# A change to a kernel

A Trainium2 kernel in raw Bass. Each change is traced through the code before it is run; then its result is given, and at the end why.

## The inputs

From the reference program:

~~~python
D_MODEL = 1024
BATCH = 1
SEQ = 256
DEPTH = 2
MEM_TOKENS = 256
HEAD_DIM = 64
MIX_WIDTH = D_MODEL
MEM_HEADS = 4
MEM_WIDTH = MEM_HEADS * HEAD_DIM
MAIN_WIDTH = MIX_WIDTH - MEM_WIDTH
S5_GROUP_DIM = 16
S5_GROUPS = MAIN_WIDTH // S5_GROUP_DIM
S5_STATE = 64
S5_DT_MIN = 0.001
S5_DT_MAX = 0.1
MOBA_HEADS = MAIN_WIDTH // HEAD_DIM
MOBA_KV_HEADS = 4
MOBA_GROUP = MOBA_HEADS // MOBA_KV_HEADS
KV_WIDTH = MOBA_KV_HEADS * HEAD_DIM
MOBA_BLOCK = 256
MOBA_TOP_BLOCKS = 3
MOBA_Q_CHUNK = 16
D_FF_DENSE = 256 * ((8 * D_MODEL // 3 + 255) // 256)
N_EXPERTS = 8
TOP_K = 2
D_FF_EXPERT = 7 * D_MODEL // 2
N_A_LAYERS = DEPTH // 2
RMS_EPS = 1e-6
NEG_INF = -1e30
kernel_name = "yoco_s5_moba_mem_moe_trunk"
~~~

The reference program's inputs, by name, type and shape:

~~~text
x: float32 [1, 256, 1024]
mem: float32 [1, 256, 1024]
l0_mix_norm: float32 [1024]
l0_w_in: float32 [1024, 1024]
l0_s5_lam_re: float32 [48, 64]
l0_s5_lam_im: float32 [48, 64]
l0_s5_log_dt: float32 [48]
l0_s5_b_re: float32 [48, 64, 16]
l0_s5_b_im: float32 [48, 64, 16]
l0_s5_c_re: float32 [48, 16, 64]
l0_s5_c_im: float32 [48, 16, 64]
l0_s5_d: float32 [768]
l0_s5_w_glu: float32 [768, 768]
l0_s5_b_glu: float32 [768]
l0_mem_norm: float32 [1024]
l0_w_mem_k: float32 [1024, 256]
l0_w_mem_v: float32 [1024, 256]
l0_mem_q_gain: float32 [64]
l0_mem_k_gain: float32 [64]
l0_w_out: float32 [1024, 1024]
l0_ffn_norm: float32 [1024]
l0_ffn_w_gate: float32 [1024, 2816]
l0_ffn_w_up: float32 [1024, 2816]
l0_ffn_w_down: float32 [2816, 1024]
kv_norm: float32 [1024]
kv_w_k: float32 [1024, 256]
kv_w_v: float32 [1024, 256]
kv_k_gain: float32 [64]
l1_mix_norm: float32 [1024]
l1_w_in: float32 [1024, 1024]
l1_moba_q_gain: float32 [64]
l1_mem_norm: float32 [1024]
l1_w_mem_k: float32 [1024, 256]
l1_w_mem_v: float32 [1024, 256]
l1_mem_q_gain: float32 [64]
l1_mem_k_gain: float32 [64]
l1_w_out: float32 [1024, 1024]
l1_ffn_norm: float32 [1024]
l1_moe_router: float32 [1024, 8]
l1_moe_w_gate: float32 [8, 1024, 3584]
l1_moe_w_up: float32 [8, 1024, 3584]
l1_moe_w_down: float32 [8, 3584, 1024]
~~~

## The kernel

This version passes the check below. Parts that the changes do not touch are left out, as marked.

~~~python
import math
import numpy as np
import concourse.bass as bass
from concourse import mybir
from contextlib import ExitStack
P = 128
T = 256
TM = T // P
D = 1024
KT = D // P
HD = 64
GROUPS, GDIM, NSTATE = 48, 16, 64
# ... lines 13 to 15 left out
CHUNKS = T // STEPS
NE, FFE = 8, 3584
CAP = 128
# ... lines 19 to 23 left out
SLOT = 4096
NSLOT = 7
PART = SLOT // 4
# ... lines 27 to 29 left out
G_MIX0, G_MEM0, G_FFN0, G_KV, G_MIX1, G_MEM1, G_FFN1, G_BGLU = (8 * n for n in range(8))
G_ROWS = 8 * 7 + 6
def trunk(nc, w, out):
    fp, f32r, i32 = mybir.dt.float32, mybir.dt.float32r, mybir.dt.int32
    ALU, ACT, AX = mybir.AluOpType, mybir.ActivationFunctionType, mybir.AxisListType
    ctx = ExitStack()
    with ctx:
        ctx.enter_context(nc.allow_non_contiguous_dma(reason="short head gain vectors"))
        sems = {}
        def S(name):
            if name not in sems:
                sems[name] = ctx.enter_context(nc.semaphore(name))
            return sems[name]
# ... lines 43 to 45 left out
        PS = [ctx.enter_context(nc.psum_tensor(f"bank{b}", [P, 512], fp)) for b in range(8)]
        def at(off, *shape, rows=P, row0=0):
            n = int(np.prod(shape))
            assert off >= RING_END or off + n <= RING_END
            v = ring[row0:row0 + rows, off:off + n] if off < RING_END else work[row0:row0 + rows, off - RING_END:off - RING_END + n]
            if len(shape) == 2:
                v = v.rearrange("p (a b) -> p a b", a=shape[0])
            if len(shape) == 3:
                v = v.rearrange("p (a b c) -> p a b c", a=shape[0], b=shape[1])
            return v
# ... lines 56 to 68 left out
        HT = at(HT0, KT, T)
        CT0 = 34816
        CT = at(CT0, KT, T)
        A0, B0, C0 = 36864, 43008, 49152
# ... lines 73 to 79 left out
        gT = take_c(G_ROWS)
# ... lines 81 to 95 left out
        GWC, GC = take_c(TM, 1), take_c(1)
# ... lines 97 to 104 left out
        VX = at(CT0, 2, PAIRS, CHUNKS)
# ... lines 106 to 124 left out
        zr, zi, er, kk, rr, sn, cs = (tr(P, rows=PAIRS) for _ in range(7))
        fr, fi, t0, t1, t2 = (tr(P, rows=PAIRS) for _ in range(5))
# ... lines 127 to 130 left out
        assert 3000 + 1024 <= SLOT
        MEMR = at(CT0, TM, D)
        MT = [at(12288, KT, T), at(14336, KT, T)]
        MKR = [at(8192 + 3000, TM, 256), at(C0 + 4 * T, TM, 256)]
        sqk = at(KX + 1536, 512)
        PB0, PT0, QT0 = at(HS0, 4, 2 * T), at(A0, 4, 2 * T), at(KX, 4, T, rows=HD)
        SIG = at(A0 + 4608, 2, T)
# ... lines 138 to 143 stand in the diff
        HID0 = at(B0 + 5120, 4, T)
        PT1, KVR, VKV, kTkv = at(A0, 4, 2 * T), at(A0 + 2048, TM, 256), at(A0 + 2560, TM, 256), at(A0 + 3072, 4, T)
        TRI, ONES = at(A0 + 4096, P), at(A0 + 4224, P)
        MSK = at(A0 + 5120, P)
        IDB, MSKB = (nc.alloc_sbuf_tensor_at(n_, [P, P], mybir.dt.bfloat16, offset=BASE + 4 * (A0 + o_))
                     for n_, o_ in (("ident_b", 5248), ("mask_b", 5312)))
        QT1, PB1 = at(B0, 8, T), at(B0 + 4096, 4, 2 * T)
        sq1 = at(B0 + 2048, D)
        HI = hi_lo("w_hi", HT0, NH, HALF)
        LO = [hi_lo(f"w_lo{n}", n * SLOT, SLOT) for n in range(NSLOT)]
        XG = hi_lo("xg_hl", C0, 2, KT, CAP)
        AT0 = hi_lo("at0_hl", C0 + 2 * KT * CAP, 2, 4, CAP)
        mo0 = HT0 + NH * HALF
        mo = cut(mo0, B0 + 6144)
# ... lines 158 to 160 left out
        YRHL = hi_lo("yr_hl", mo0 + TM * CAP + 512, 2, D)
        PICKTR = hi_lo("pick_t", mo0 + TM * CAP + 512 + 2 * D, T)
        AT1 = hi_lo("at1_hl", mo0 + 3072, 2, 4, CAP)
        LG, SEL, RNK, EX, POS0 = (mo(TM, NE) for _ in range(5))
# ... lines 165 to 168 left out
        def q_scale(tag, h):
            return hrs[:, 16:24].rearrange("p (m h) -> p m h", m=TM)[:, :, h] if tag == "m0" else \
# ... lines 171 to 180 left out
        def cols(name, n0, n, kt=KT):
            return [(lambda s: s[:, 0:kt * n].rearrange("p (k n) -> p k n", k=kt),
                     w[name][:, n0:n0 + n].rearrange("(k p) n -> p k n", p=P))]
        def kv_pair(a, b):
            return [(lambda s: s[:, 0:2048].rearrange("p (k n) -> p k n", k=KT), w[a].rearrange("(k p) n -> p k n", p=P)),
                    (lambda s: s[:, 2048:4096].rearrange("p (k n) -> p k n", k=KT), w[b].rearrange("(k p) n -> p k n", p=P))]
        def rows_of(name, r0, r):
            return [(lambda s: s[:, 0:r // P * D].rearrange("p (k n) -> p k n", n=D),
                     w[name][r0:r0 + r, :].rearrange("(k p) n -> p k n", p=P))]
        FCH = [512] * 5 + [256]
# ... lines 191 to 197 stand in the diff
                stream.append((f"u{c}", cols("l0_ffn_w_up", 512 * c, FCH[c])))
# ... lines 199 to 206 stand in the diff
            return n % 2 if n < 6 else (n - 4) % NSLOT
        filled, need = [0] * NSLOT, []
        for n, (_, dmas) in enumerate(stream):
            filled[slot_of(n)] += 16 * len(dmas)
            need.append(filled[slot_of(n)])
# ... lines 212 to 217 left out
        full = [S(f"slot_full{s}") for s in range(NSLOT)]
        def e_slot(q):
            return slot_of(NA + q)
# ... lines 221 to 223 left out
        bank_full = [S(f"bank_full{b}") for b in range(8)]
        bank_free = [S(f"bank_free{b}") for b in range(8)]
        uses, units = [0] * 8, {}
# ... lines 227 to 242 left out
        def unit(pe, key, b, turn=None):
            n = uses[b]
            uses[b] += 1
            units[key] = (b, n)
            if turn is not None:
                pe.wait_ge(bank_free[b], turn.value(n, PER[b]))
            elif n:
                pe.wait_ge(bank_free[b], n)
            return PS[b]
        def ready(ins, key):
            ins.then_inc(bank_full[units[key][0]], 1)
        def got(eng, key, turn=None):
            b, n = units[key]
            eng.wait_ge(bank_full[b], n + 1 if turn is None else turn.value(n + 1, PER[b]))
            return PS[b]
        def free(ins, key):
            ins.then_inc(bank_free[units[key][0]], 1)
        def read_out(eng, key, turn=None):
            b, n = units[key]
            eng.wait_ge(bank_free[b], n + 1 if turn is None else turn.value(n + 1, PER[b]))
# ... lines 263 to 267 left out
        GT_AT = 2 * items.index(("g", 3))
        XG_AT = 2 * items.index(("d", NC_E - 2)) + 1
        LEAD = NH - 1
        def part_free(eng, n, turn, key):
            if n in ends_bank:
                kind, c = ends_bank[n]
                got(eng, (key, "y", 1) if kind == "d" else (key, "gu", c, "gu".index(kind)), turn)
            else:
                eng.wait_ge(S("part_used"), turn.count("part_used", sum(r not in ends_bank for r in range(n + 1))))
        fparts, f_last = [], {}
        for name in NAMES:
            if name[0] in "gud" and name[1:].isdigit():
                c = int(name[1:])
                for j in range(KT * FCH[c] // PART):
                    fparts.append((name[0], c, j))
                f_last[name] = len(fparts) - 1
        f_bank = {f_last[f"u{c}"]: ("h", c, FCH[c] // P - 1) for c in range(len(FCH))}
        f_bank[f_last[f"d{len(FCH) - 1}"]] = ("ffn", 3)
        def f_free(eng, n):
            if n in f_bank:
                got(eng, f_bank[n])
# ... lines 289 to 294 stand in the diff
            mm = nc.tensor.matmul
            st = [0]
            def item(name):
# ... lines 298 to 305 stand in the diff
                pe.wait_ge(bank_free[b], uses[b])
                for _ in range(n):
                    mm(PS[b][:, 0:P], lhsT=ident, rhs=ident, start=True, stop=True)
# ... lines 309 to 311 left out
            for q in range(4):
                p = unit(pe, ("xT0", q), q)
# ... lines 314 to 316 left out
                ready(last, ("xT0", q))
            pe.wait_ge(S("ld_gains"), 16 * 8)
            p = unit(pe, "gT", 4)
            ready(transpose(p[:, 0:G_ROWS], grow, G_ROWS), "gT")
            def proj_half(name, src, tag, h, banks, cols=None, between=None):
                s = item(name)
                for m in range(TM):
                    if between and m == 1:
                        between()
                    p = unit(pe, (tag, h, m), banks[2 * h + m])
                    for k in range(KT):
                        if cols and m == 0 and k % 2 == 0:
                            read_out(pe, (cols, k // 2))
                        last = mm(p[:, :], lhsT=src[:, k, m * P:(m + 1) * P], rhs=s[:, k * 512:(k + 1) * 512],
                                  start=(k == 0), stop=(k == KT - 1))
                    ready(last, (tag, h, m))
                item_done[name] = units[(tag, h, TM - 1)]
# ... lines 334 to 361 left out
            def proj_kv(name, src, tag, banks):
                s = item(name)
                for m in range(TM):
                    p = unit(pe, (tag, m), banks[m])
                    for h in range(2):
                        for k in range(KT):
                            last = mm(p[:, h * 256:(h + 1) * 256], lhsT=src[:, k, m * P:(m + 1) * P],
                                      rhs=s[:, h * 2048 + k * 256:h * 2048 + (k + 1) * 256],
                                      start=(k == 0 and h == 0), stop=(k == KT - 1), skip_group_check=True)
                    ready(last, (tag, m))
                item_done[name] = units[(tag, TM - 1)]
# ... lines 373 to 395 left out
            for j in range(PAIRS):
                for ri in range(2):
                    b, c0 = (vb[ri], j * CHUNKS) if j < 16 else (vb[2], (ri * 8 + j - 16) * CHUNKS)
# ... lines 399 to 436 left out
            def attention(tag, heads, masked, pbuf, pt_sb, banks):
                LB, PB = banks
                ng = len(heads) // 2
                def logits(n):
# ... lines 441 to 447 left out
                    for m in range(TM):
                        for a in range(2):
                            _, q, k, _, _ = heads[2 * n + a]
# ... lines 451 to 467 left out
                def outs(n):
# ... lines 469 to 471 left out
                    for kt_ in range(TM):
                        for a in range(2):
                            m0 = P if kt_ and masked(2 * n + a) else 0
# ... lines 475 to 479 left out
            lg, fl, ou, ng = attention("m0", M0_HEADS, lambda h: False, PB0, PT0, ((0, 1, 2, 3), (6, 7)))
# ... lines 481 to 500 left out
            for n in range(3):
                p = unit(pe, ("yT", n), 6 + n % 2)
                for k in range(STEPS):
                    last = transpose(p[:, k * 64:(k + 1) * 64], Ysb[:, k, n * P:(n + 1) * P], 64)
                ready(last, ("yT", n))
# ... lines 506 to 508 left out
            sa = item("glua")
            sb_ = item("glub")
            for n in range(6):
                s, n0, wn = (sa, n * P, 512) if n < 4 else (sb_, (n - 4) * P, 256)
                p = unit(pe, ("glu", n), 4 + n % 4)
                for k in range(6):
                    last = mm(p[:, 0:T], lhsT=s[:, k * wn + n0:k * wn + n0 + P], rhs=GT6[:, k], start=(k == 0), stop=(k == 5))
                ready(last, ("glu", n))
                if n < 2:
                    lg(n)
# ... lines 519 to 541 stand in the diff
                    src = HS
                    pe.wait_ge(S("rows_" + tag), TM)
                for key in parts:
                    read_out(pe, key)
                for q in range(4):
                    p = unit(pe, ("T" + tag, q), q)
# ... lines 548 to 550 left out
                                             src[:, m, k * P:(k + 1) * P])
                    ready(last, ("T" + tag, q))
            idle_products(5, 24)
            rows_to_cols("f0")
# ... lines 555 to 564 stand in the diff
                if kind == "g" and j == 0:
                    hp = [unit(pe, ("h", c, f), f) for f in range(nf)]
                if kind == "d" and j == 0:
                    pe.wait_ge(S("hid_lo"), c + 1)
                    if c == 0:
                        acc = [unit(pe, ("ffn", b), 4 + b) for b in range(4)]
                pe.wait_ge(S("f_lo"), n + 1)
                hl = FPART[:, n % NFP, 0], FPART[:, n % NFP, 1]
                if kind == "d":
                    for m in range(TM):
                        for b in range(2):
                            end = c == len(FCH) - 1 and j == nf - 1
                            last = three(acc[2 * b + m][:, :], [HIDHL[:, c % 2, x, j, m * P:(m + 1) * P] for x in range(2)],
                                         [w_[:, b * 512:(b + 1) * 512] for w_ in hl], c == 0 and j == 0, end)
                            if end:
                                ready(last, ("ffn", 2 * b + m))
                else:
                    h, kpp = "gu".index(kind), PART // FCH[c]
                    for kk_ in range(kpp):
                        k = j * kpp + kk_
                        for f in range(nf):
                            o = kk_ * FCH[c] + f * P
                            last = three(hp[f][:, h * T:(h + 1) * T], [w_[:, o:o + P] for w_ in hl],
                                         [HTHL[:, x, k] for x in range(2)], h == 0 and k == 0, k == KT - 1,
                                         skip_group_check=True)
                            if h == 1 and k == KT - 1:
                                ready(last, ("h", c, f))
# ... lines 592 to 601 stand in the diff
                for m in range(TM):
# ... lines 603 to 615 stand in the diff
                for b in range(2):
                    p = unit(pe, ("q1T", 2 * h + b), banks[b])
                    for i in range(2):
# ... lines 619 to 621 left out
                    ready(last, ("q1T", 2 * h + b))
            lg, fl, ou, ng = attention("a1", A1_HEADS, lambda h: h < 12, PB1, PT1, ((0, 1, 2, 3), (6, 7, 4, 5)))
            win1b(0)
# ... lines 625 to 631 left out
            win1b(1)
            for m in range(TM):
                read_out(pe, ("mkT", 1, m))
            for n in range(ng):
                fl(n)
                if n == 2:
                    for b in range(2, 4):
                        read_out(pe, ("q1T", b))
                if n + 2 < ng:
                    lg(n + 2)
# ... lines 642 to 650 stand in the diff
            for q in range(4):
                read_out(pe, ("Tf1", q))
            pe.wait_ge(S("ld_router"), 16)
            p = unit(pe, "router", 4)
            for m in range(TM):
                for k in range(KT):
                    last = mm(p[:, m * NE:(m + 1) * NE], lhsT=HT[:, k, m * P:(m + 1) * P], rhs=ROUT[:, k],
                              start=(k == 0), stop=(k == KT - 1), skip_group_check=True)
            ready(last, "router")
# ... lines 660 to 662 left out
            p = unit(pe, "place", 5)
            for col, terms in ((0, ((TRI, 0),)), (1, ((ONES, 0), (TRI, 1))), (2, ((ONES, 0), (ONES, 1)))):
                for q, (mat, m) in enumerate(terms):
                    last = mm(p[:, col * NE:(col + 1) * NE], lhsT=mat, rhs=SEL[:, m],
                              start=(q == 0), stop=(q == len(terms) - 1), skip_group_check=True)
            ready(last, "place")
# ... lines 669 to 765 left out
            with pe.If(over > 0):
                pe.wait_ge(S("gate_zero"), 1)
                passes("over", NE, PASSES * NE)
# ... lines 769 to 779 stand in the diff
                for dst, src in stream[n][1]:
                    sp.dma_start(dst(at(slot_of(n) * SLOT, SLOT)), src).then_inc(full[slot_of(n)], 16)
            for m in range(TM):
                sp.dma_start(XS[:, m], w["x"][0, m * P:(m + 1) * P, :]).then_inc(S(f"ld_x{m}"), 16)
            def load(dst, src, sem):
                sp.dma_start(dst, src).then_inc(S(sem), 16)
            for n in range(NA):
                s = slot_of(n)
                prev = [q for q in range(n) if slot_of(q) == s]
                if NAMES[n] == "glub":
                    sp.wait_ge(S("kst_d"), 1)
                    sp.wait_ge(S("tm_zero"), 1)
                    Kr, row = Kst.rearrange("p k j o -> p (k j o)"), PAIRS * GDIM
                    for k in range(STEPS):
                        for g2 in range(2):
                            sp.dma_start(Tm[k * GDIM:(k + 1) * GDIM, g2, k * row:STEPS * row],
                                         Kr[g2 * GDIM:(g2 + 1) * GDIM, 0:(STEPS - k) * row]).then_inc(S("tm"), 16)
                if prev:
                    used(prev[-1])
# ... lines 799 to 806 left out
                if n == 1:
                    for m in range(TM):
                        sp.dma_start(MEMR[:, m], w["mem"][0, m * P:(m + 1) * P, :]).then_inc(S(f"ld_mem{m}"), 16)
# ... lines 810 to 822 left out
                if NAMES[n] == "memkv1":
# ... lines 824 to 826 left out
                    for s in range(STEPS):
                        for m in range(TM):
                            sp.dma_start(U4[m * 16:(m + 1) * 16, s], HS[s:P:STEPS, m, 0:MAIN]).then_inc(S(f"u_step{s}"), 16)
            def load_expert(e, q):
                kind, c = items[q]
                slot = at(e_slot(q) * SLOT, SLOT)
                if kind == "d":
                    src = w["l1_moe_w_down"][bass.ds(e, 1), c * 512:(c + 1) * 512, :].rearrange("e (k p) n -> p (e k) n", p=P)
                    sp.dma_start(slot.rearrange("p (k n) -> p k n", n=D), src).then_inc(full[e_slot(q)], 16)
                else:
                    src = w["l1_moe_w_gate" if kind == "g" else "l1_moe_w_up"][bass.ds(e, 1), :, c * 512:(c + 1) * 512] \
                        .rearrange("e (k p) n -> p (e k) n", p=P)
                    sp.dma_start(slot.rearrange("p (k n) -> p k n", n=512), src).then_inc(full[e_slot(q)], 16)
# ... lines 840 to 857 left out
            sp.wait_ge(S("flag"), 1)
# ... lines 859 to 864 left out
            with sp.If(over > 0):
                first_items(Turn(NE - 1, 0), NE - 1, EARLY, NSLOT, "main")
                passes("over", NE, PASSES * NE)
                sp.wait_ge(S("x_final"), 1)
                sp.dma_start(out[0].rearrange("(m p) n -> p m n", p=P), XS).then_inc(S("stored_over"), 16)
                sp.wait_ge(S("stored_over"), 16)
            sp.wait_ge(S("stored"), 64)
        @block.gpsimd
        def _(pool):
            g = nc.gpsimd
            n_chain = [0]
            def link(ins):
                n_chain[0] += 1
                ins.then_inc(S("pool_chain"), 1)
                pool.wait_ge(S("pool_chain"), n_chain[0])
# ... lines 880 to 885 left out
            def root(tag, n, src, dst, width):
                pool.wait_ge(S("ss_" + tag), n)
                link(g.tensor_scalar(src, src, 1.0 / width, EPS, ALU.mult, ALU.add))
                g.tensor_tensor(dst, src, mh[:, 0:src.shape[-1]], ALU.pow).then_inc(S("rs_" + tag), 1)
# ... lines 890 to 895 left out
            def complex_sums(dst, tag, n0, ops):
                for n in range(PAIRS // 2):
                    pool.wait_ge(S("prods"), 4 * (n0 + n + 1))
                    b = (n0 + n) % 2
                    for ri in range(2):
                        last = g.tensor_tensor(dst[:, ri, 2 * n:2 * n + 2], prod[:, b, 2 * ri].rearrange("p (j c) -> p j c", j=2),
# ... lines 902 to 904 left out
            complex_sums(Wt, "w", 0, (ALU.subtract, ALU.add))
# ... lines 906 to 911 left out
            complex_sums(CA, "ca", 12, (ALU.add, ALU.subtract))
# ... lines 913 to 916 left out
            got(pool, ("V", 2))
            g.memset(Tm, 0.0).then_inc(S("tm_zero"), 1)
            for jq in range(6):
# ... lines 920 to 925 stand in the diff
            link(g.memset(TRI, 1.0))
            g.memset(ONES, 1.0).then_inc(S("tri"), 1)
            link(g.memset(MSK, 0.0))
            g.affine_select(out=TRI, in_=TRI, compare_op=ALU.is_gt, fill=0.0, base=0,
                            pattern=[[1, P]], channel_multiplier=-1).then_inc(S("tri"), 1)
            g.affine_select(out=MSK, in_=MSK, compare_op=ALU.is_ge, fill=NEG, base=0,
                            pattern=[[-1, P]], channel_multiplier=1).then_inc(S("tri"), 1)
# ... lines 933 to 941 stand in the diff
            ac = nc.scalar.activation
            def load(dst, src, sem):
                act.dma_start(dst, src).then_inc(S(sem), 16)
# ... lines 945 to 947 left out
            for r, name in ((G_MIX0, "l0_mix_norm"), (G_MEM0, "l0_mem_norm"), (G_FFN0, "l0_ffn_norm"), (G_KV, "kv_norm"),
                            (G_MIX1, "l1_mix_norm"), (G_MEM1, "l1_mem_norm"), (G_FFN1, "l1_ffn_norm")):
# ... lines 950 to 957 left out
            def scale_rows(src, tag, col, done):
                act.wait_ge(S("rs_" + tag), 1)
                for m in range(TM):
                    ac(HS[:, m], src[:, m], ACT.Copy, scale=rs[:, col + m:col + m + 1]).then_inc(S(done), 1)
# ... lines 962 to 1001 left out
            for s in range(0, STEPS, 2):
                act.wait_ge(S(f"u_step{s}"), 32)
                ac(U5[:, :, s * GDIM:(s + 1) * GDIM], U4[:, s].rearrange("p (g i) -> p g i", i=GDIM), ACT.Copy).then_inc(S("u5_act"), 1)
# ... lines 1005 to 1012 left out
            for n in range(3):
                p = got(act, ("V", n))
                dst, src = (VX[:, n, 0:16], p[:, :].rearrange("p (j c) -> p j c", c=CHUNKS)) if n < 2 else \
                    (VX[:, :, 16:24], p[:, :].rearrange("p (r j c) -> p r j c", r=2, c=CHUNKS))
                free(ac(dst, src, ACT.Copy), ("V", n))
            for jq in range(6):
                p = got(act, ("K", jq))
                free(ac(Kst[:, :, jq * 4:jq * 4 + 4], p[0:32, :].rearrange("p (a k o) -> p k a o", a=4, k=STEPS), ACT.Copy), ("K", jq))
            act.wait_ge(S("gp"), 3)
            def mem_keys_out(l):
                for m in range(TM):
                    got(act, ("mkT", l, m))
                for m in range(TM):
                    p = got(act, ("mkT", l, m))
                    if l:
                        cp = ac(kT1[:, :, m * P:(m + 1) * P], p[:, 0:2 * P].rearrange("p (h t) -> p h t", h=2), ACT.Copy,
                                scale=gp[:, 1:2])
                    else:
                        cp = ac(kT0[:, :, m * P:(m + 1) * P], p[0:HD, :].rearrange("p (h t) -> p h t", h=4), ACT.Copy,
                                scale=gp[0:HD, 0:1])
                    free(cp, ("mkT", l, m))
            mem_keys_out(0)
            for m in range(TM):
                p = got(act, ("q0T", m))
                free(ac(QT0[:, :, m * P:(m + 1) * P], p[0:HD, :].rearrange("p (h t) -> p h t", h=4), ACT.Copy), ("q0T", m))
            act.wait_ge(S("scan"), 1)
            act.wait_ge(S("xbd_zero"), 1)
# ... lines 1040 to 1045 stand in the diff
                    p = PS_OF(tag, n, a)
                    for m in range(TM):
                        nk = P * (m + 1) if masked(2 * n + a) else T
                        c = 2 * a + m
                        last = ac(pbuf[:, (n % 2) * 2 + a, m * T:m * T + nk], p[:, m * T:m * T + nk], ACT.Exp,
                                  bias=snm[:, n % 2, c:c + 1], scale=q_scale(tag, heads[2 * n + a][0])[:, m:m + 1], accum_out=ssum[:, n % 2, c:c + 1])
                    free(last, (tag, "L", n, a))
            def PS_OF(tag, n, a):
                return PS[units[(tag, "L", n, a)][0]]
            def pt_out(tag, n, pt, masked):
                for a in range(2):
# ... lines 1057 to 1059 left out
                    free(ac(d[:, 0:nk], p[:, 0:nk], ACT.Copy), (tag, "PT", n, a))
            kv_out("mkv1", 0, lambda m: mkrow(1, m), lambda m: vM[1][:, m])
            for n in range(1, 6, 2):
                p = got(act, ("Y", n))
                free(ac(Ysb[:, :, n * 64:(n + 1) * 64].rearrange("p k (a o) -> p k a o", a=4),
                        p[0:64, :].rearrange("p (a k o) -> p k a o", a=4, k=STEPS), ACT.Copy), ("Y", n))
            for n in range(3):
# ... lines 1067 to 1070 left out
                free(last, ("yT", n))
            for n in range(6):
                if n == 2:
                    for i in range(2):
                        softmax("m0", i, PB0, lambda h: False, M0_HEADS)
                if n >= 2:
# ... lines 1077 to 1084 stand in the diff
            def norm(tag, col, parts, rows=True):
                for key in parts:
                    read_out(act, key)
# ... lines 1088 to 1092 left out
            def f_hi(n):
                kind, c, j = fparts[n]
                it = NAMES.index(f"{kind}{c}")
                if j == 0:
                    act.wait_ge(full[slot_of(it)], need[it])
                if n >= NFP:
                    f_free(act, n - NFP)
                ac(FPART[:, n % NFP, 0], at(slot_of(it) * SLOT + j * PART, PART), ACT.Copy).then_inc(S("f_hi"), 1)
            act.wait_ge(S("ct0"), 6)
            for n in range(2):
                got(act, ("m0", "O", n))
            for n in range(NFP):
                f_hi(n)
            norm("f0", 0, [("wout0", h, m) for h in range(2) for m in range(TM)])
            for q in range(4):
                p = got(act, ("Tf0", q))
                for a in range(2):
                    k = 2 * q + a
                    last = ac(HTHL[:, 0, k], p[:, a * T:(a + 1) * T], ACT.Copy, scale=gT[:, G_FFN0 + k:G_FFN0 + k + 1])
                last.then_inc(S("ht_hi"), 1)
            for n in range(NFP, len(fparts) + NFP):
# ... lines 1114 to 1120 left out
                if n - NFP in f_bank and fparts[n - NFP][0] == "u":
                    c = fparts[n - NFP][1]
                    nf = FCH[c] // P
                    for f in range(nf):
# ... lines 1125 to 1133 stand in the diff
            def q_pairs_out(b):
                p = got(act, ("q1T", b))
                free(ac(QT1[:, 2 * b:2 * b + 2], p[:, :].rearrange("p (h t) -> p h t", h=2), ACT.Copy), ("q1T", b))
# ... lines 1137 to 1139 left out
            for i in range(2):
                cp = ac(kTkv[half(i), i:4:2], p[half(i), :].rearrange("p (h t) -> p h t", h=2), ACT.Copy,
                        scale=gp[half(i), 2:3])
            free(cp, "kvT")
            win1_out(1, 0)
            q_pairs_out(1)
            ng = len(A1_HEADS) // 2
            for n in range(2):
                softmax("a1", n, PB1, lambda h: h < 12, A1_HEADS)
            win1_out(1, 1)
            for n in range(ng):
                pt_out("a1", n, PT1, lambda h: h < 12)
# ... lines 1152 to 1158 left out
            def hi(n, q_turn):
                q, j = n // 2, n % 2
                if j == 0:
                    act.wait_ge(full[e_slot(q)], q_turn.weights(e_need(q)))
                ac(w_hi(n), at(e_slot(q) * SLOT + j * HALF, HALF), ACT.Copy).then_inc(S("hi"), 1)
# ... lines 1164 to 1174 left out
            def expert(turn, key):
                later = Turn(turn.i + 1, turn.start)
                for s in range(NPT):
# ... lines 1178 to 1185 left out
                    if k in FLIP_AT:
                        p = got(act, (key, "aT", FLIP_AT[k]), turn)
                        ac(AT[FLIP_AT[k] % 2][:, 0].rearrange("p f t -> p (f t)"), p[:, 0:4 * CAP], ACT.Copy).then_inc(S("hi_small"), 1)
# ... lines 1189 to 1194 left out
                    if k == NPT - 1:
                        read_out(act, (key, "gt"), turn)
                        for b in range(2):
                            p = got(act, (key, "y", b), turn)
                            ac(YRHL[0:CAP, 0, b * 512:(b + 1) * 512], p[0:CAP, :], ACT.Copy,
                               scale=GC[0:CAP]).then_inc(S("yr_hi"), 1)
# ... lines 1201 to 1214 left out
        def _(dve):
            v = nc.vector
            n_chain = [0]
            def link(ins):
                n_chain[0] += 1
                ins.then_inc(S("dve_chain"), 1)
                dve.wait_ge(S("dve_chain"), n_chain[0])
                return ins
            tt, tsc = v.tensor_tensor, v.tensor_scalar
# ... lines 1224 to 1245 left out
            tsc(t0, rr, -1.0, None, ALU.mult).then_inc(S("ang"), 1)
            dve.wait_ge(S("ang"), 1)
            link(tt(t0, t0, rr, ALU.max))
            tsc(kk, t0, -1.0, math.pi / 2, ALU.mult, ALU.add).then_inc(S("ang"), 1)
# ... lines 1250 to 1283 left out
            tsc(t0[0:1, 0:1], t0[0:1, 0:1], 1.0, None, ALU.mult).then_inc(S("s5_cm"), 1)
            tsc(t1[0:1, 0:1], t1[0:1, 0:1], 1.0, None, ALU.mult).then_inc(S("s5_pw"), 1)
# ... lines 1286 to 1302 left out
            def head_norm(rows, nh, tag, c0, sq, done):
# ... lines 1304 to 1309 left out
                v.tensor_reduce(out=hss[:, c0:c0 + nh], in_=sqv[:, 0:nh], axis=AX.X, op=ALU.add).then_inc(S("ss_" + tag), 1)
# ... lines 1311 to 1343 left out
            for n, (a, b) in enumerate(((hg[:, 0:1], hg[:, 1:2]), (hg[:, 2:3], hg[:, 3:4]), (hg[:, 4:5], hgk))):
                tsc(gp[:, n:n + 1], a, b, SCALE, ALU.mult, ALU.mult).then_inc(S("gp"), 1)
# ... lines 1346 to 1374 left out
            def normalise(tag, n, pbuf, masked):
                for a in range(2):
                    read_out(dve, (tag, "L", n, a))
                    link(v.reciprocal(srec[:, n % 2, 2 * a:2 * a + 2], ssum[:, n % 2, 2 * a:2 * a + 2]))
                    for m in range(TM):
                        nk = P * (m + 1) if masked(2 * n + a) else T
# ... lines 1381 to 1386 stand in the diff
            no = lambda h: False
            for n in range(0, 6, 2):
                p = got(dve, ("Y", n))
                free(v.tensor_copy(Ysb[:, :, n * 64:(n + 1) * 64].rearrange("p k (a o) -> p k a o", a=4),
# ... lines 1391 to 1394 left out
            for n in range(6):
                if n == 2:
                    dve.wait_ge(S("rs_q0"), 1)
                    maxima("m0", 0, no, M0_HEADS)
                    maxima("m0", 1, no, M0_HEADS)
                    normalise("m0", 0, PB0, no)
# ... lines 1401 to 1408 stand in the diff
                    x = XS[:, m, h * 512:(h + 1) * 512]
                    free(tt(x, x, p[:, :], ALU.add), key)
            def cols_out(tag, outs):
                for q in (0, 2):
                    p = got(dve, ("T" + tag, q))
                    for dst, row in outs:
                        for a in range(2):
                            k = 2 * q + a
                            last = tsc(dst[:, k], p[:, a * T:(a + 1) * T], gT[:, row + k:row + k + 1], None, ALU.mult)
                    free(last, ("T" + tag, q))
            def f_lo(n):
                kind, c, j = fparts[n]
                it = NAMES.index(f"{kind}{c}")
                dve.wait_ge(S("f_hi"), n + 1)
                tt(FPART[:, n % NFP, 1], at(slot_of(it) * SLOT + j * PART, PART), FPART[:, n % NFP, 0].bitcast(fp),
                   ALU.subtract).then_inc(S("f_lo"), 1)
            for n in range(NFP):
                f_lo(n)
            residual([(h, m, ("wout0", h, m)) for h in range(2) for m in range(TM)])
            for q in range(4):
                dve.wait_ge(S("ht_hi"), q + 1)
                p = PS[units[("Tf0", q)][0]]
                for a in range(2):
                    k = 2 * q + a
                    last = v.scalar_tensor_tensor(HTHL[:, 1, k], p[:, a * T:(a + 1) * T], gT[:, G_FFN0 + k:G_FFN0 + k + 1],
                                                  HTHL[:, 0, k].bitcast(fp), ALU.mult, ALU.subtract)
                free(last, ("Tf0", q))
            n_sg = 0
            for n in range(NFP, len(fparts) + NFP):
                if n < len(fparts):
                    f_lo(n)
                if n - NFP + 1 in f_bank and n - NFP + 1 < len(fparts) and fparts[n - NFP + 1][0] == "u":
# ... lines 1441 to 1443 left out
                    for f in range(FCH[c] // P):
                        n_sg += 1
                        dve.wait_ge(S("sg0"), n_sg)
                        free(tt(HID0[:, f], SG0[:, f], PS[units[("h", c, f)][0]][:, T:2 * T], ALU.mult), ("h", c, f))
                if n - NFP in f_bank and fparts[n - NFP][0] == "u":
                    c = fparts[n - NFP][1]
                    nf = FCH[c] // P
                    dve.wait_ge(S("hid_hi"), c + 1)
# ... lines 1452 to 1461 stand in the diff
                          sq1[:, m * 512:(m + 1) * 512], None)
            def q_pairs_out(b):
                p = got(dve, ("q1T", b))
                free(v.tensor_copy(QT1[:, 2 * b:2 * b + 2], p[:, :].rearrange("p (h t) -> p h t", h=2)), ("q1T", b))
# ... lines 1466 to 1474 left out
            ng = len(A1_HEADS) // 2
            for n in range(2):
                maxima("a1", n, ca, A1_HEADS)
            for n in range(2):
                normalise("a1", n, PB1, ca)
            for n in range(ng):
# ... lines 1481 to 1501 left out
            def lo(turn, n):
                q, j = n // 2, n % 2
                dve.wait_ge(S("hi"), turn.count("hi", n + 1))
                tt(LO[e_slot(q)][:, j * HALF:(j + 1) * HALF], at(e_slot(q) * SLOT + j * HALF, HALF), w_hi(n).bitcast(fp),
                   ALU.subtract).then_inc(S("lo"), 1)
# ... lines 1507 to 1522 left out
            tsc(SEL, RNK, 1.5, None, ALU.is_lt).then_inc(S("sel"), 1)
            link(v.tensor_reduce(out=vt[:, 0:2], in_=LG, axis=AX.X, op=ALU.max))
            tt(LG, LG, vt[:, 0:2].unsqueeze(2).to_broadcast([P, TM, NE]), ALU.subtract).then_inc(S("rt_d"), 1)
# ... lines 1526 to 1541 left out
            tsc(flag, vt[:, 6:7], CAP + 0.5, None, ALU.is_gt).then_inc(S("flag"), 1)
# ... lines 1543 to 1632 left out
~~~

## The check

Each version is built for the chip and then run in the instruction-level simulator with its race detector on. The run must end, and the outputs must be finite and agree with the reference within bounds. A version can fail by a data race, a semaphore race, a deadlock, NaN or inf, wrong values, a read of memory that it has not written, or a refusal by the build. The simulator fills memory that was never written with NaN and refuses most reads of bytes that still belong to an earlier tile.

## Change 1, to the kernel above

~~~diff
--- before.py
+++ after.py
@@ -138,6 +138,8 @@
         def hi_lo(name, off, *shape):
             return nc.alloc_sbuf_tensor_at(name, [P, *shape], f32r, offset=BASE + 4 * off)
         HTHL = hi_lo("ht_hl", HT0, 2, KT, T)
+        CTH0 = hi_lo("ct_hi", B0, KT, T)
+        HTLO1 = hi_lo("ht_lo", A0, KT, T)
         FPART = hi_lo("fpart_hl", A0, NFP, 2, PART)
         HIDHL = hi_lo("hid_hl", B0, 2, 2, 4, T)
         SG0 = at(B0 + 4096, 4, T)
@@ -191,7 +193,8 @@
         stream = [("win0a", cols("l0_w_in", 0, 512)), ("win0b", cols("l0_w_in", 512, 512)),
                   ("memkv0", kv_pair("l0_w_mem_k", "l0_w_mem_v")), ("memkv1", kv_pair("l1_w_mem_k", "l1_w_mem_v")),
                   ("glua", cols("l0_s5_w_glu", 0, 512, 6)), ("glub", cols("l0_s5_w_glu", 512, 256, 6)),
-                  ("wout0a", cols("l0_w_out", 0, 512)), ("wout0b", cols("l0_w_out", 512, 512))]
+                  ("wout0a", cols("l0_w_out", 0, 512)), ("wout0a_hi", []),
+                  ("wout0b", cols("l0_w_out", 512, 512)), ("wout0b_hi", [])]
         for c in range(len(FCH) + 1):
             if c < len(FCH):
                 stream.append((f"g{c}", cols("l0_ffn_w_gate", 512 * c, FCH[c])))
@@ -199,8 +202,10 @@
             if c >= 1:
                 stream.append((f"d{c - 1}", rows_of("l0_ffn_w_down", 512 * (c - 1), FCH[c - 1])))
         stream += [("kv", kv_pair("kv_w_k", "kv_w_v")),
-                   ("win1a", cols("l1_w_in", 0, 512)), ("win1b", cols("l1_w_in", 512, 512)),
-                   ("wout1a", cols("l1_w_out", 0, 512)), ("wout1b", cols("l1_w_out", 512, 512))]
+                   ("win1a", cols("l1_w_in", 0, 512)), ("win1a_hi", []),
+                   ("win1b", cols("l1_w_in", 512, 512)), ("win1b_hi", []),
+                   ("wout1a", cols("l1_w_out", 0, 512)), ("wout1a_hi", []),
+                   ("wout1b", cols("l1_w_out", 512, 512)), ("wout1b_hi", [])]
         NA = len(stream)
         NAMES = [n for n, _ in stream]
         def slot_of(n):
@@ -289,6 +294,25 @@
             else:
                 eng.wait_ge(S("f_used"), sum(r not in f_bank for r in range(n + 1)))
         item_done = {}
+        def consumed(eng, n):
+            if NAMES[n] in f_last:
+                f_free(eng, f_last[NAMES[n]])
+            else:
+                b, use = item_done[NAMES[n]]
+                eng.wait_ge(bank_full[b], use + 1)
+        def weight_halves(name):
+            n = NAMES.index(name)
+            return LO[slot_of(n + 1)], LO[slot_of(n)]
+        def weight_part(name, c0, n):
+            i = NAMES.index(name)
+            return (LO[slot_of(i + 1)][:, c0:c0 + n], LO[slot_of(i)][:, c0:c0 + n],
+                    at(slot_of(i) * SLOT + c0, n))
+        def weights_there(eng, name):
+            i = NAMES.index(name)
+            eng.wait_ge(full[slot_of(i)], need[i])
+            prev = [q for q in range(i + 1) if slot_of(q) == slot_of(i + 1)]
+            if prev:
+                consumed(eng, prev[-1])
         block = ctx.enter_context(nc.Block())
         @block.tensor
         def _(pe):
@@ -298,8 +322,28 @@
                 n = st[0]
                 assert NAMES[n] == name, (NAMES[n], name)
                 st[0] += 1
+                if NAMES[st[0]] == name + "_hi":
+                    st[0] += 1
                 pe.wait_ge(full[slot_of(n)], need[n])
                 return at(slot_of(n) * SLOT, SLOT)
+            def three(p, xs, ws, start, stop, **kw):
+                for q, (a, b) in enumerate(((0, 0), (1, 0), (0, 1))):
+                    last = mm(p, lhsT=xs[a], rhs=ws[b], start=start and q == 0, stop=stop and q == 2, **kw)
+                return last
+            def wide(name, tag, h, m, bank, xs, stage, ahead=None):
+                if m == 0:
+                    item(name)
+                ws = weight_halves(name)
+                p = unit(pe, (tag, h, m), bank)
+                for k in range(KT):
+                    if ahead and h == 0 and m == 0:
+                        ahead(k)
+                    if m == 0 and k % 2 == 0:
+                        pe.wait_ge(S(stage + "_lo"), 4 * h + k // 2 + 1)
+                    last = three(p[:, :], [x[:, k, m * P:(m + 1) * P] for x in xs], [w_[:, k * 512:(k + 1) * 512] for w_ in ws],
+                                 k == 0, k == KT - 1)
+                ready(last, (tag, h, m))
+                item_done[name] = item_done[name + "_hi"] = units[(tag, h, m)]
             def transpose(o, i, rows=P):
                 return nc.tensor.transpose(o, i, ident[0:rows, 0:rows])
             def idle_products(b, n):
@@ -519,23 +563,19 @@
                 if n == 3 or n == 5:
                     item_done["glua" if n == 3 else "glub"] = units[("glu", n)]
             fl(0)
-            ou(0)
-            fl(1)
-            ou(1)
-            def proj_out(names, tag, banks):
-                for h, name in enumerate(names):
-                    s = item(name)
-                    for m in range(TM):
-                        p = unit(pe, (tag, h, m), banks[2 * h + m])
-                        for k in range(KT):
-                            last = mm(p[:, :], lhsT=CT[:, k, m * P:(m + 1) * P], rhs=s[:, k * 512:(k + 1) * 512],
-                                      start=(k == 0), stop=(k == KT - 1))
-                        ready(last, (tag, h, m))
-                    item_done[name] = units[(tag, h, TM - 1)]
-            pe.wait_ge(S("ct0"), 6)
-            for n in range(2):
-                read_out(pe, ("m0", "O", n))
-            proj_out(("wout0a", "wout0b"), "wout0", (0, 1, 2, 3))
+            def state_space_and_memory(k):
+                if k == 3:
+                    ou(0)
+                    fl(1)
+                if k == 6:
+                    ou(1)
+                if k < 6:
+                    pe.wait_ge(S("ct0_lo"), k + 1)
+                else:
+                    pe.wait_ge(S("m0_ct"), k - 5)
+            for h, name in enumerate(("wout0a", "wout0b")):
+                for m in range(TM):
+                    wide(name, "wout0", h, m, 2 * h + m, (CTH0, HTHL[:, 1]), "wout0", state_space_and_memory)
             mem_keys(1, (6, 7))
             def rows_to_cols(tag, src=None, parts=()):
                 if src is None:
@@ -555,10 +595,6 @@
             idle_products(5, 7)
             for q in range(4):
                 read_out(pe, ("Tf0", q))
-            def three(p, xs, ws, start, stop, **kw):
-                for q, (a, b) in enumerate(((0, 0), (1, 0), (0, 1))):
-                    last = mm(p, lhsT=xs[a], rhs=ws[b], start=start and q == 0, stop=stop and q == 2, **kw)
-                return last
             st[0] += len(f_last)
             for n, (kind, c, j) in enumerate(fparts):
                 nf = FCH[c] // P
@@ -592,10 +628,13 @@
                 if n not in f_bank:
                     last.then_inc(S("f_used"), 1)
             rows_to_cols("kv", XS, [("ffn", b) for b in range(4)])
+            pe.wait_ge(S("ct_kv_act"), 2)
+            pe.wait_ge(S("ct_kv_dve"), 2)
+            proj_kv("kv", CT, "kv", (4, 5))
             for q in range(4):
                 read_out(pe, ("Tkv", q))
-            proj_kv("kv", CT, "kv", (4, 5))
-            proj_half("win1a", HT, "win1", 0, (0, 1, 4, 5))
+            for m in range(TM):
+                wide("win1a", "win1", 0, m, m, (HTHL[:, 0], HTLO1), "win1")
             pe.wait_ge(S("kv_rows"), 1)
             p = unit(pe, "kvT", 6)
             for i in range(2):
@@ -603,13 +642,7 @@
                     last = transpose(p[:, i * T + m * P:i * T + (m + 1) * P], KVR[:, m, i * P:(i + 1) * P])
             ready(last, "kvT")
             def win1b(m):
-                s = item("win1b") if m == 0 else at(slot_of(NAMES.index("win1b")) * SLOT, SLOT)
-                p = unit(pe, ("win1", 1, m), 4 + m)
-                for k in range(KT):
-                    last = mm(p[:, :], lhsT=HT[:, k, m * P:(m + 1) * P], rhs=s[:, k * 512:(k + 1) * 512],
-                              start=(k == 0), stop=(k == KT - 1))
-                ready(last, ("win1", 1, m))
-                item_done["win1b"] = units[("win1", 1, m)]
+                wide("win1b", "win1", 1, m, 4 + m, (HTHL[:, 0], HTLO1), "win1")
             def q_pairs(h, banks):
                 for m in range(TM):
                     read_out(pe, ("win1", h, m))
@@ -642,9 +675,10 @@
                 if n == 0:
                     q_pairs(1, (4, 5))
                 ou(n)
-            for n in range(ng):
-                read_out(pe, ("a1", "O", n))
-            proj_out(("wout1a", "wout1b"), "wout1", (0, 1, 2, 3))
+            for h, name in enumerate(("wout1a", "wout1b")):
+                for m in range(TM):
+                    wide(name, "wout1", h, m, 2 * h + m, (HTHL[:, 0], HTHL[:, 1]), "wout1",
+                         lambda k: pe.wait_ge(S("a1_ct"), k + 1))
             idle_products(7, 6)
             rows_to_cols("f1", XS, [("wout1", h, m) for h in range(2) for m in range(TM)])
             idle_products(7, 7)
@@ -769,11 +803,7 @@
         @block.sync
         def _(sp):
             def used(n):
-                if NAMES[n] in f_last:
-                    f_free(sp, f_last[NAMES[n]])
-                else:
-                    b, use = item_done[NAMES[n]]
-                    sp.wait_ge(bank_full[b], use + 1)
+                consumed(sp, n)
             def e_used(turn, q, key):
                 part_free(sp, 2 * q + 1, turn, key)
             def load_static(n):
@@ -920,6 +950,16 @@
                 read_out(pool, ("K", jq))
             g.tensor_tensor(Kst[:, 0], Kst[:, 0], MD, ALU.add).then_inc(S("kst_d"), 1)
             root("mk1", 1, hss[:, 8:16], hrs[:, 8:16], HD)
+            for n in range(6):
+                pool.wait_ge(S("ct0"), n + 1)
+                link(g.tensor_copy(CTH0[:, n], CT[:, n]))
+                g.tensor_tensor(HTHL[:, 1, n], CT[:, n], CTH0[:, n].bitcast(fp), ALU.subtract).then_inc(S("ct0_lo"), 1)
+            def o_halves(tag, n, dst, k):
+                read_out(pool, (tag, "O", n))
+                link(g.tensor_copy(dst[:, k], CT[:, k]))
+                g.tensor_tensor(HTHL[:, 1, k], CT[:, k], dst[:, k].bitcast(fp), ALU.subtract).then_inc(S(tag + "_ct"), 1)
+            for n in range(2):
+                o_halves("m0", n, CTH0, 6 + n)
             root("f0", 2, ss[:, 0:2], rs[:, 0:2], D)
             root("kv", 2, ss[:, 2:4], rs[:, 2:4], D)
             got(pool, ("ffn", 3))
@@ -933,9 +973,24 @@
             pool.wait_ge(S("tri"), 3)
             g.tensor_copy(IDB[:, :], ident).then_inc(S("mask_b"), 1)
             g.tensor_copy(MSKB[:, :], MSK).then_inc(S("mask_b"), 1)
+            def out_weights(name, c0, n):
+                hi_, lo_, x = weight_part(name, c0, n)
+                link(g.tensor_copy(hi_, x))
+                return g.tensor_tensor(lo_, x, hi_.bitcast(fp), ALU.subtract)
+            weights_there(pool, "wout1a")
+            for c in range(2):
+                out_weights("wout1a", c * PART, PART).then_inc(S("wout1_lo"), 1)
             root("kvh", 1, hss[:, 0:8], hrs[:, 0:8], HD)
+            for c in range(2, 4):
+                out_weights("wout1a", c * PART, PART).then_inc(S("wout1_lo"), 1)
             root("q1a", 2, hss[:, 8:24], hrs[:, 8:24], HD)
             root("q1b", 2, hss[:, 24:40], hrs[:, 24:40], HD)
+            weights_there(pool, "wout1b")
+            for n in range(8):
+                o_halves("a1", n, HTHL[:, 0], n)
+                last = out_weights("wout1b", n * PART // 2, PART // 2)
+                if n % 2 == 1:
+                    last.then_inc(S("wout1_lo"), 1)
             root("f1", 2, ss[:, 0:2], rs[:, 0:2], D)
         @block.scalar
         def _(act):
@@ -1040,6 +1095,11 @@
             for g2 in range(2):
                 ac(Xbd[g2 * 64:(g2 + 1) * 64, 1, :, g2 * 32 + 1:g2 * 32 + 32], VX[g2 * 64:(g2 + 1) * 64, 1, :, 0:31],
                    ACT.Copy).then_inc(S("xbd"), 1)
+            def weights_hi(name, stage, c):
+                if c == 0:
+                    weights_there(act, name)
+                hi_, _, x = weight_part(name, c * PART, PART)
+                ac(hi_, x, ACT.Copy).then_inc(S(stage + "_hi"), 1)
             def softmax(tag, n, pbuf, masked, heads):
                 for a in range(2):
                     act.wait_ge(S(tag + "_max"), 2 * n + a + 1)
@@ -1077,8 +1137,13 @@
                     act.wait_ge(S("ct0"), n - 1)
                 p = got(act, ("glu", n))
                 free(ac(SIG[:, n % 2], p[:, 0:T], ACT.Sigmoid, bias=gT[:, G_BGLU + n:G_BGLU + n + 1]), ("glu", n))
+                if n in (3, 4):
+                    for c in range(2 * (n - 3), 2 * (n - 3) + 2):
+                        weights_hi("wout0a", "wout0", c)
             for n in range(2):
                 pt_out("m0", n, PT0, lambda h: False)
+            for c in range(4):
+                weights_hi("wout0b", "wout0", c)
             def cols_out(tag, outs):
                 for q in (1, 3):
                     gains_out("T" + tag, q, outs)
@@ -1125,9 +1190,25 @@
                         read_out(act, ("h", c, f))
                     ac(HIDHL[:, c % 2, 0, 0:nf], HID0[:, 0:nf], ACT.Copy).then_inc(S("hid_hi"), 1)
             norm("kv", 2, [("ffn", b) for b in range(4)], rows=False)
-            cols_out("kv", [(CT, G_KV), (HT, G_MIX1)])
+            for q in (1, 3):
+                p = got(act, ("Tkv", q))
+                for a in range(2):
+                    last = ac(CT[:, 2 * q + a], p[:, a * T:(a + 1) * T], ACT.Copy, scale=gT[:, G_KV + 2 * q + a:G_KV + 2 * q + a + 1])
+                last.then_inc(S("ct_kv_act"), 1)
+            for q in (1, 3, 0, 2):
+                if q % 2 == 0:
+                    act.wait_ge(S("ct_kv_dve"), q // 2 + 1)
+                p = got(act, ("Tkv", q))
+                for a in range(2):
+                    k = 2 * q + a
+                    last = ac(HTHL[:, 0, k], p[:, a * T:(a + 1) * T], ACT.Copy, scale=gT[:, G_MIX1 + k:G_MIX1 + k + 1])
+                last.then_inc(S("ht1_hi"), 1)
+            for c in range(4):
+                weights_hi("win1a", "win1", c)
             act.wait_ge(S("rs_kv"), 1)
             kv_out("kv", 2, lambda m: KVR[:, m], lambda m: VKV[:, m])
+            for c in range(4):
+                weights_hi("win1b", "win1", c)
             def win1_out(h, m):
                 p = got(act, ("win1", h, m))
                 free(ac(HS[:, m, h * 512:(h + 1) * 512], p[:, :], ACT.Copy, scale=rs[:, 2 + m:3 + m]), ("win1", h, m))
@@ -1381,6 +1462,10 @@
                         x = pbuf[:, (n % 2) * 2 + a, m * T:m * T + nk]
                         last = tsc(x, x, srec[:, n % 2, 2 * a + m:2 * a + m + 1], None, ALU.mult)
                     last.then_inc(S(tag + "_p"), 1)
+            def weights_lo(name, stage, h, c):
+                dve.wait_ge(S(stage + "_hi"), 4 * h + c + 1)
+                hi_, lo_, x = weight_part(name, c * PART, PART)
+                tt(lo_, x, hi_.bitcast(fp), ALU.subtract).then_inc(S(stage + "_lo"), 1)
             def o_out(tag, n, heads):
                 p = got(dve, (tag, "O", n))
                 free(v.tensor_copy(CT[:, heads[2 * n][4]], p[:, 0:T]), (tag, "O", n))
@@ -1401,8 +1486,13 @@
                     normalise("m0", 1, PB0, no)
                 read_out(dve, ("glu", n))
                 tt(CT[:, n], SIG[:, n % 2], GT6[:, n], ALU.mult).then_inc(S("ct0"), 1)
+                if n in (3, 4):
+                    for c in range(2 * (n - 3), 2 * (n - 3) + 2):
+                        weights_lo("wout0a", "wout0", 0, c)
             o_out("m0", 0, M0_HEADS)
             o_out("m0", 1, M0_HEADS)
+            for c in range(4):
+                weights_lo("wout0b", "wout0", 1, c)
             def residual(keys):
                 for h, m, key in keys:
                     p = got(dve, key)
@@ -1452,10 +1542,26 @@
                     tt(HIDHL[:, c % 2, 1, 0:nf], HID0[:, 0:nf], HIDHL[:, c % 2, 0, 0:nf].bitcast(fp),
                        ALU.subtract).then_inc(S("hid_lo"), 1)
             residual([(h, m, ("ffn", 2 * h + m)) for h in range(2) for m in range(TM)])
-            cols_out("kv", [(CT, G_KV), (HT, G_MIX1)])
+            for q in (0, 2):
+                p = got(dve, ("Tkv", q))
+                for a in range(2):
+                    last = tsc(CT[:, 2 * q + a], p[:, a * T:(a + 1) * T], gT[:, G_KV + 2 * q + a:G_KV + 2 * q + a + 1], None, ALU.mult)
+                last.then_inc(S("ct_kv_dve"), 1)
+            for i, q in enumerate((1, 3, 0, 2)):
+                dve.wait_ge(S("ht1_hi"), i + 1)
+                p = PS[units[("Tkv", q)][0]]
+                for a in range(2):
+                    k = 2 * q + a
+                    last = v.scalar_tensor_tensor(HTLO1[:, k], p[:, a * T:(a + 1) * T], gT[:, G_MIX1 + k:G_MIX1 + k + 1],
+                                                  HTHL[:, 0, k].bitcast(fp), ALU.mult, ALU.subtract)
+                free(last, ("Tkv", q))
+            for c in range(4):
+                weights_lo("win1a", "win1", 0, c)
             for m in range(TM):
                 read_out(dve, ("kv", m))
             head_norm([(heads_of(KVR.rearrange("p a b -> p (a b)")), 8)], 8, "kvh", 0, sq1, "kv_rows")
+            for c in range(4):
+                weights_lo("win1b", "win1", 1, c)
             def q_squares(h, m, tag):
                 read_out(dve, ("win1", h, m))
                 head_norm([(heads_of(HS[:, m, h * 512:(h + 1) * 512]), 8)], 8, tag, 8 + 16 * h + 8 * m,
~~~

### Trace

1. Hunks in diff order.
- Aliases: `CTH0` at B0 (2048 words), `HTLO1` at A0 (2048 words).
- `stream`: empty `_hi` entries after wout0a/b, win1a/b and wout1a/b. They take slots but no DMAs.
- Helpers: `consumed`, `weight_halves`, `weight_part`, `weights_there`.
- PE: `item` skips `_hi`; `three` moves up; `wide` is new; wout0, win1 and wout1 become three-product; ou/fl of m0 move inside wout0; kv gets `ct_kv_*` waits.
- SP: `used` calls `consumed`.
- Pool: halves of CT (`ct0_lo`, `m0_ct`, `a1_ct`) and of the wout1 weights (`wout1_lo`).
- ACT and DVE: hi and lo weight halves, the split of Tkv.

2. Slots. `return n % 2 if n < 6 else (n - 4) % NSLOT`. wout0a is n=6, slot 2; its `_hi` n=7, slot 3; wout0b n=8, slot 4; `_hi` slot 5; g0 n=10, slot 6; u0 slot 0. Eighteen FFN items fill n=10..27. kv is 28 (slot 3), win1a 29 (4), `_hi` 30 (5), win1b 31 (6), `_hi` 32 (0), wout1a 33 (1), `_hi` 34 (2), wout1b 35 (3), `_hi` 36 (4); NA=37. Each pair's hi slot follows its own, so `LO[slot_of(n + 1)]` and `LO[slot_of(n)]` differ.

3. `item` and its counter. After wout0b, st is 10; `st[0] += len(f_last)` gives 28, which is kv. The last item, wout1b, makes st 36, and `NAMES[36]` exists. `item_done[name + "_hi"]` is set, so a later `used(prev[-1])` that lands on a `_hi` entry finds its key.

4. Is slot 3 free when ACT writes it? It once held `MT` (12288..16384). `weights_there` finds no earlier stream user. It waits for wout0a in slot 2, which SP issues after glub; glub waited for memkv1 (slot 1), glua for memkv0 (slot 0). So both `MT` reads are over. ACT also reaches glu n=3 only after the yT outputs and both m0 softmaxes, so Y and the logits are done. Other residents, and the waits at 799 to 806, are left out.

5. In-place lo. DVE `tt(lo_, x, hi_.bitcast(fp), ...)` writes slot bytes it reads at the same element, after `wait_ge(S(stage + "_hi"), 4 * h + c + 1)`. Chunk c covers 1024 columns, k=2c and 2c+1. PE at m=0, even k waits `4 * h + k // 2 + 1`: k=0 needs 1, k=2 needs 2, k=6 needs 4; for h=1, 5..8. Counts agree.

6. wout0 on PE. At k=0 the wait is ct0_lo 1; at k=3 `ou(0)`, `fl(1)`, then ct0_lo 4; at k=6 `ou(1)`, then m0_ct 1; k=7 needs 2. Pool: ct0 1..6, then `read_out(pool, (tag, "O", n))`, satisfied by DVE's `o_out`. Could this cycle? DVE's o_out follows its six glus and the wout0a lo chunks. Those need ACT chunks at n=3 and 4, and ACT's `pt_out` follows. PE has already issued every glu and `fl(0)`. The weight load is the only outside input. Nothing waits on the open bank 0, provided O and PT use banks (6, 7) as the call suggests; the bank choice in `outs` is left out.

7. m0 overwrites. `CTH0` occupies B0..B0+2048. FFN later writes HIDHL there after an h bank completes; PE executes that after wout0, and the Trainium skill's TensorE page says matmuls start and complete in program order. `HTHL[:, 1]` is next written by DVE after Tf0, also after wout0. Whether GT6 or QT0 sits on these words in layer 0 is left out. Pool writes `HTHL[:, 1, 0]` as soon as ct0 is 1, so an overlap there with an access that is not ordered before that write would race.

8. Tkv. ACT copies q=1, 3 to CT, DVE q=0, 2. ACT then makes hi in order 1, 3, 0, 2, and for even q waits `ct_kv_dve` 1 or 2. DVE takes lo of the same q after `ht1_hi` i+1. So do ACT and DVE ever read one bank together? Bank 1: ACT copy, ACT hi, then DVE. Bank 0: DVE copy, ACT hi, DVE lo. No pair overlaps, which the PSUM page of the Trainium skill demands even for two reads. PE's kv waits for 2 and 2; `read_out(pe, ("Tkv", q))` then covers both HT halves, since only DVE's lo frees.

9. `HTLO1` at A0 against PT1. PT1 is written after `fl(0)`, which PE issues after `win1b(1)`, the last reader. FPART readers finished before Tkv. KVR starts at A0+2048, just past the end.

10. wout1 on Pool. `weights_there(pool, "wout1a")`: full of slot 1, and slot 2's previous user n=27 is d5, closed by ("ffn", 3). Two chunks, root kvh, two chunks: `wout1_lo` 4. For wout1b, slot 3's load waits for kv; slot 4's last user is win1a, whose bank_full is waited. SP does not stall before wout1a on anything later, because slots 4, 5, 6, 0, 1, 2 were all FFN. Loop n=0..7 covers 512 columns each; increments at odd n bring 5..8. An even n's subtraction has no increment, but the Pool cores take their shares in order, so the odd one's completion on all cores follows it.

11. `a1` halves go to `HTHL[:, 0]` and `[:, 1]`. The last readers of the first are win1b(0) and (1), issued before O; DVE's free of O follows. CT index n is assumed to equal `heads[2 * n][4]`; the list is left out, though QT1 pairs run in that order. The removed wait on all O banks is replaced by `a1_ct` k+1, which follows each `read_out`.

12. win1b on ACT comes after `kv_out`, which needs rs_kv; Pool's root kv precedes its weight work. kvT needs kv_rows, from DVE before win1b lo. No cycle.

13. Operands. Pool touches SBUF only. Both matmul operands are float32r in every `three`. Expert slots follow from NA; `e_slot(0)` becomes 5, last used by win1a_hi, and `item_done` knows it.

14. Weighing: every count, slot and bank traced closes. The riskiest new access is Pool's early write of `HTHL[:, 1]` and `CTH0` over layer 0 leftovers, with the early hi write to slot 3. Its `MT` part is closed by the glub load's wait on memkv1, while the remaining layout is not printed. The forecast is a pass, with a data race as the likeliest alternative.

Verdict before the run: it passes the check (chance of passing: 66 in 100).

### Result

The version passed the check. It also gave the right result on a Trainium2 chip.

## Why change 1 passed

A near version failed with a data race:

~~~text
PsumBankConflict: PSUM bank conflict (core 0): Activation READ(bank0) and the earlier DVE READ(bank0) both use PSUM bank 0, partitions 0-31, and nothing orders them: the earlier instruction is DVE instruction #421 and engine Activation is only synchronized with DVE instructions through #419.
[cut]
~~~

From that version to this one:

~~~diff
--- before.py
+++ after.py
@@ -629,5 +629,6 @@
                     last.then_inc(S("f_used"), 1)
             rows_to_cols("kv", XS, [("ffn", b) for b in range(4)])
-            pe.wait_ge(S("ct_kv"), 4)
+            pe.wait_ge(S("ct_kv_act"), 2)
+            pe.wait_ge(S("ct_kv_dve"), 2)
             proj_kv("kv", CT, "kv", (4, 5))
             for q in range(4):
@@ -1194,6 +1195,8 @@
                 for a in range(2):
                     last = ac(CT[:, 2 * q + a], p[:, a * T:(a + 1) * T], ACT.Copy, scale=gT[:, G_KV + 2 * q + a:G_KV + 2 * q + a + 1])
-                last.then_inc(S("ct_kv"), 1)
-            for q in range(4):
+                last.then_inc(S("ct_kv_act"), 1)
+            for q in (1, 3, 0, 2):
+                if q % 2 == 0:
+                    act.wait_ge(S("ct_kv_dve"), q // 2 + 1)
                 p = got(act, ("Tkv", q))
                 for a in range(2):
@@ -1544,7 +1547,7 @@
                 for a in range(2):
                     last = tsc(CT[:, 2 * q + a], p[:, a * T:(a + 1) * T], gT[:, G_KV + 2 * q + a:G_KV + 2 * q + a + 1], None, ALU.mult)
-                last.then_inc(S("ct_kv"), 1)
-            for q in range(4):
-                dve.wait_ge(S("ht1_hi"), q + 1)
+                last.then_inc(S("ct_kv_dve"), 1)
+            for i, q in enumerate((1, 3, 0, 2)):
+                dve.wait_ge(S("ht1_hi"), i + 1)
                 p = PS[units[("Tkv", q)][0]]
                 for a in range(2):
~~~

The place that broke in the near version was the split of the transposed tiles `("Tkv", q)`, each in PSUM bank q through `unit(pe, ("T" + tag, q), q)`. DVE copies q=0 and q=2 to `CT`, and ACT then reads the same banks for `HTHL[:, 0, k]`. `got(act, ("Tkv", q))` waits only for PE's `bank_full`, so it orders nothing between ACT and DVE.

The near version looped `for q in range(4):` and began at q=0 with no DVE wait. Its message reports an Activation READ and an earlier DVE READ of bank 0 that nothing orders; the DVE read is the `CT` copy, since DVE's low half of q=0 waits for an `ht1_hi` that ACT raises only after its own read of that bank.

Here the order is `(1, 3, 0, 2)`, and `act.wait_ge(S("ct_kv_dve"), q // 2 + 1)` waits for 1 before q=0 and 2 before q=2. DVE alone raises that semaphore, so ACT's own increments cannot meet the wait, as they could on a shared `ct_kv`. DVE's low halves follow `ht1_hi` i+1 in the same order, so no bank is read by both at once. PE now waits for 2 and 2.

The rule, that two engines may not read one bank and quadrant together, comes from the message and from the Trainium skill's PSUM page, which measured ScalarE against VectorE reads as colliding.

The trace in hindsight. The forecast was right. Step 8 decided it: it asked whether ACT and DVE ever read one bank together, and closed the even banks with `ct_kv_dve` 1 or 2 and bank 1 with `ht1_hi`. Recounted, the waits are 1 for q=0, 2 for q=2, and `ht1_hi` 1 to 4.

Steps 4, 6, 7 and 11 rested partly on left-out lines: earlier residents of slot 3, the banks in `outs`, the layer 0 words under `CTH0` and `HTHL[:, 1]`, and the order of `A1_HEADS`. The pass settles these doubts for this version in the checker, and the right result on the chip agrees. Step 14 ranked step 7's overlap, with step 4's early write to slot 3, as the riskiest, while the near version failed at the place step 8 had closed.

To carry over. When a second engine is made to read a PSUM bank that another engine already reads, check for a wait on that engine's own count before the new read; a wait on the matmul's `bank_full` does not order the two readers.
